# A change to a kernel

A Trainium2 kernel in Tile. Each change is traced through the code before it is run; then its result is given, and at the end why.

## The inputs

From the reference program:

~~~python
D_MODEL = 1024
BATCH = 1
SEQ = 256
DEPTH = 1
DEC_BATCH = 8
DEC_SEQ = 8
PAST_LEN = 1024
PAGE_SIZE = 128
MIX_WIDTH = D_MODEL
ATT_HEADS = 8
HEAD_DIM = 64
ATT_WIDTH = ATT_HEADS * HEAD_DIM
BLOCK = 256
TOPK = 3
QUERY_ROWS = 128
ROPE_THETA = 10000.0
SSM_HEADS = 8
SSM_HEAD_DIM = 64
SSM_INNER = SSM_HEADS * SSM_HEAD_DIM
SSM_GROUPS = 2
SSM_STATE = 128
CONV_W = 4
CONV_DIM = SSM_INNER + 2 * SSM_GROUPS * SSM_STATE
SSD_CHUNK = 128
IN_COLS = 3 * ATT_WIDTH + SSM_INNER + CONV_DIM + SSM_HEADS
MEM_LEN = 256
X_HEADS = 4
X_HEAD_DIM = 128
X_WIDTH = X_HEADS * X_HEAD_DIM
D_FF = 4 * D_MODEL
EPS = 1e-6
kernel_name = 'moba_ssd_parallel_hybrid_step'
~~~

The reference program's inputs, by name, type and shape:

~~~text
x_prompt: float32 [1, 256, 1024]
x_sample: float32 [8, 8, 1024]
mem_prompt: float32 [1, 256, 1024]
cache_k: float32 [1, 80, 128, 8, 64]
cache_v: float32 [1, 80, 128, 8, 64]
page_table: int32 [8, 8]
state_conv: float32 [1, 8, 3, 1024]
state_ssm: float32 [1, 8, 8, 64, 128]
cache_mem_k: float32 [1, 8, 256, 4, 128]
cache_mem_v: float32 [1, 8, 256, 4, 128]
ln_mix_g: float32 [1, 1024]
w_in: float32 [1, 1024, 3080]
q_norm_g: float32 [1, 64]
k_norm_g: float32 [1, 64]
conv_w: float32 [1, 4, 1024]
conv_b: float32 [1, 1024]
dt_bias: float32 [1, 8]
a_log: float32 [1, 8]
d_skip: float32 [1, 8]
ssm_norm_g: float32 [1, 512]
w_out: float32 [1, 1024, 1024]
ln_x_g: float32 [1, 1024]
ln_mem_g: float32 [1, 1024]
wq_x: float32 [1, 1024, 512]
wk_x: float32 [1, 1024, 512]
wv_x: float32 [1, 1024, 512]
qx_norm_g: float32 [1, 128]
kx_norm_g: float32 [1, 128]
wo_x: float32 [1, 512, 1024]
ln_mlp_g: float32 [1, 1024]
w_up: float32 [1, 1024, 4096]
w_down: float32 [1, 4096, 1024]
~~~

## The kernel

This version passes the check below. Parts that the changes do not touch are left out, as marked.

~~~python
from contextlib import ExitStack
import numpy as np
import concourse.bacc as bacc
import concourse.bass as bass
import concourse.tile as tile
from concourse import mybir
from concourse.bass_utils import run_bass_kernel_spmd
F32 = mybir.dt.float32
F32R = mybir.dt.float32r
I32 = mybir.dt.int32
AF = mybir.ActivationFunctionType
ALU = mybir.AluOpType
AX = mybir.AxisListType
P = 128
TP = 256
NB = 8
TS = 8
T = TP + NB * TS
NPAGE = 8
EPS = 1e-6
NEG = -1.0e30
MAGIC = float(0x5F3759DF)
CH = {}
# ... lines 24 to 28 left out
NCHUNK = _at
CST = {}
# ... lines 31 to 35 left out
NCST = _at
PRM = {}
# ... lines 38 to 41 left out
    PRM[_n] = (_at, _at + _c)
    _at += _c
NPRM = _at
NTMP = 12
NKV = 6
AHEAD = 2000
AHEAD2 = 400
def _constants():
    c = np.zeros((P, NCST), np.float32)
    i = np.arange(P)
    def put(name, a):
        lo, hi = CST[name]
        c[:, lo:hi] = a
# ... lines 55 to 59 left out
    bq, tq = (i % 32) // 16, i % 8
# ... lines 61 to 67 left out
    same = s[:, None] // TS == s[None, :] // TS
# ... lines 69 to 87 left out
    r = np.concatenate([np.tile(cos, (4, 1)), np.concatenate([-sin, sin, -sin, sin])], axis=1)
    return c, r.astype(np.float32)
def _rows(w):
    k, m = w.shape
    return w.reshape(k // P, P, m // P, P).transpose(2, 1, 0, 3)
def _layout(a):
# ... lines 94 to 118 left out
    def put(name, v):
        lo, hi = PRM[name]
        p[:, lo:hi] = v
    def cols(v):
        return v.reshape(-1, P).T
# ... lines 124 to 131 left out
    for n, s in (("qg", f["q_norm_g"][0]), ("kg", f["k_norm_g"][0])):
        put(n, np.tile(s, 2)[:, None])
        put(n + "s", np.tile(np.concatenate([s[32:], s[:32]]), 2)[:, None])
# ... lines 135 to 142 left out
_OUT = {"yT": (P, 8, T), "kT": (P, 4, T), "v": (T, 512), "conv": (P, 8, 27), "ssm_p": (P, 512),
        "ssm_s": (NB, P, 512), "mkT": (P, 4, 256), "mvo": (256, 512)}
def _body(tc, nc, I, O):
    V, A, G, S, PE = nc.vector, nc.scalar, nc.gpsimd, nc.sync, nc.tensor
    ctx = ExitStack()
    def pool(name, st=ctx, **kw):
        return st.enter_context(tc.tile_pool(name=name, bufs=1, **kw))
    uid = [0]
    def tl(pl, shape, tag, dt=F32, bufs=1):
        uid[0] += 1
        return pl.tile(shape, dt, tag=tag, name=f"{tag}_{uid[0]}", bufs=bufs)
    cp = pool("cst")
    wp = pool("wgt")
    bg = pool("big")
    tp_ = pool("tmp")
    psp = pool("ps", space=bass.MemoryType.PSUM)
    p1s = ExitStack()
    p1 = pool("p1", st=p1s, side="right")
    stA = ExitStack()
    sa = pool("sa", st=stA)
    def mm():
        return tl(psp, [P, 512], "mm", bufs=3)
    def ms():
        return tl(psp, [P, 512], "ms", bufs=3)
    def sc():
        return tl(psp, [P, 1024], "sc", bufs=1)
    def tm(n=512, dt=F32):
        return tl(tp_, [P, n], "t", dt, bufs=NTMP)
    def bigr():
        return tl(bg, [P, 8, T], "big", F32R, bufs=4)
    def bigf(shape=(P, 8, T)):
        return tl(bg, list(shape), "big", bufs=4)
    def kv(shape, dt=F32):
        return tl(p1, list(shape), "kv", dt, bufs=NKV)
    def pt_(shape):
        return tl(p1, list(shape), "p", bufs=4)
    def by_seq(ap):
        return ap.rearrange("p (b t) -> p b t", t=TS)
    def by_head(ap):
        return ap.rearrange("p (h q) -> p h q", q=64)
    prm = tl(cp, [P, NPRM], "prm")
    cst = tl(cp, [P, NCST], "cst")
    pt = tl(cp, [1, NB * NPAGE], "pt", I32)
    xT = bigf()
    raws = {}
    def load(i, ahead=True):
        with ExitStack() as st:
            if ahead:
                st.enter_context(tc.high_priority(offset=AHEAD))
            raws[i] = tl(wp, [P, 1024], "wr", bufs=4)
            S.dma_start(raws[i], I["w"][i])
    S.dma_start(prm, I["prm"])
    S.dma_start(xT[:, 0:2, :], I["xT"][:, 0:2, :])
    load(CH["q"], False)
    for h in range(1, 4):
        S.dma_start(xT[:, 2 * h:2 * h + 2, :], I["xT"][:, 2 * h:2 * h + 2, :])
    load(CH["q"] + 1, False)
    S.dma_start(cst, I["cst"])
    rc, rn = tm(264), tm(264)
# ... lines 202 to 204 left out
    def C(name):
        lo, hi = CST[name]
        return cst[:, lo:hi]
    def R(name):
        lo, hi = PRM[name]
        return prm[:, lo:hi]
    ident = C("ident")
    def transpose(out, in_):
        n = in_.shape[0]
        PE.transpose(out, in_, ident[:n, :n])
    def chunk(i):
        if i not in raws:
            load(i)
        raw = raws.pop(i)
        with tc.high_priority(offset=AHEAD2):
            hi = tl(wp, [P, 1024], "wh", F32R, bufs=3)
            A.activation(hi, raw, AF.Copy)
            lo = tl(wp, [P, 1024], "wl", F32R, bufs=3)
            V.tensor_tensor(lo, raw, hi, op=ALU.subtract)
        return hi, lo
    def gemm3(out, w, cols, xh, xl, start, stop):
        hi, lo = w
        PE.matmul(out, hi[:, cols], xh, start=start, stop=False)
        PE.matmul(out, hi[:, cols], xl, start=False, stop=False)
        PE.matmul(out, lo[:, cols], xh, start=False, stop=stop)
    def gemm_tile(i, xh, xl, n=T):
        ps = mm()
        w = chunk(i)
        for kt in range(8):
            gemm3(ps[:, :n], w, slice(kt * P, kt * P + P), xh[:, kt, :n], xl[:, kt, :n], kt == 0, kt == 7)
        return ps
    def rsqrt(out, x):
        t = tm(out.shape[-1])
        V.tensor_scalar(out.bitcast(I32), x.bitcast(I32), -0.5, MAGIC, op0=ALU.mult, op1=ALU.add)
        for _ in range(3):
            V.scalar_tensor_tensor(t, out, -0.5, out, op0=ALU.mult, op1=ALU.mult)
            V.tensor_tensor(t, t, x, op=ALU.mult)
            V.scalar_tensor_tensor(out, t, 1.5, out, op0=ALU.add, op1=ALU.mult)
    def square_sum(nps, g, x, sel, start, stop):
        n = x.shape[-1]
        sq = tm(n)
        A.activation(sq, x, AF.Square)
        PE.matmul(nps[32 * g:32 * g + 32, :n], sel, sq, start=start, stop=stop)
    def to_tokens(nps, n):
        s4 = tm(384)
        A.activation(s4[:, :n], nps[:, :n], AF.Copy)
        if n % P:
            G.memset(s4[:, n:], 0.0)
        tp = ms()
        nt = -(-n // P)
        for t in range(nt):
            transpose(tp[:, P * t:P * t + P], s4[:, P * t:P * t + P])
        return tp[:, :P * nt].rearrange("p (t r) -> p t r", r=P), nt
    def row_factor(rt, nps, n):
        tp, nt = to_tokens(nps, n)
        x = tm(nt)
        V.reduce_sum(x, tp[:, :, 0:P:32], axis=AX.X)
        V.tensor_scalar(x, x, 1.0 / 1024, EPS, op0=ALU.mult, op1=ALU.add)
        rsqrt(rt, x)
    def head_factor(f, nps, n, rows, r2, r):
        tp, nt = to_tokens(nps, n)
        w = f.shape[-1] // nt
        x = tm(nt * w)
        for t in range(nt):
            V.tensor_scalar(x[:, w * t:w * t + w], rows(tp[:, t, :]), r2[:, t:t + 1], EPS, op0=ALU.mult, op1=ALU.add)
        rsqrt(f, x)
        if r is not None:
            for t in range(nt):
                V.tensor_scalar(f[:, w * t:w * t + w], f[:, w * t:w * t + w], r[:, t:t + 1], None, op0=ALU.mult)
    def spread(cols, tiles):
        ps = ms()
        for i, t in enumerate(tiles):
            m = 64 if t == 2 else P
            transpose(ps[:, P * i:P * i + m], cols(t, m))
        return ps
    def row_spread(rt, n):
        rb = tl(p1, [P, T], "rb")
        ps = spread(lambda t, m: rt[:m, t:t + 1].broadcast_to((m, P)), range(-(-n // P)))
        A.activation(rb[:, :n], ps[:, :n], AF.Copy)
        return rb
    def split(h, l, x, kt, n, g):
        A.activation(h[:, kt, :n], x[:, kt, :], AF.Copy, scale=g)
        V.scalar_tensor_tensor(l[:, kt, :n], x[:, kt, :], g, h[:, kt, :n], op0=ALU.mult, op1=ALU.subtract)
# ... lines 288 to 309 left out
    kT = tl(p1, [P, 4, T], "kT")
    v_sb = tl(p1, [P, 3, 512], "v")
    def qk_tile(n, j, nps, ps=None):
# ... lines 313 to 320 left out
        fc, fs = fac[n]
        ro = kT[:, j, :] if n == "k" else tl(sa, [P, T], "ro", bufs=4)
        t2 = tm(T)
        for e, o, i, f in ((V, ro, u, fc), (G, t2, usw, fs)):
            e.tensor_tensor(o[:, :TP], i[:, :TP], f[:, :TP], op=ALU.mult)
            e.tensor_tensor(by_seq(o[:, TP:]), by_seq(i[:, TP:]), f[:, None, TP:].broadcast_to((P, NB, TS)), op=ALU.mult)
        V.tensor_tensor(ro, ro, t2, op=ALU.add)
        return ro
    def qk_factor(nps):
        f = tm(24)
        head_factor(f, nps, T, lambda a: a.rearrange("p (j c) -> p j c", c=32)[:, :, 0:2], r64, None)
        wide = []
        for t in range(3):
            w = tm()
            V.tensor_scalar(by_head(w), f[:, 8 * t:8 * t + 8, None].broadcast_to((P, 8, 64)), rt[:, t:t + 1], None, op0=ALU.mult)
            wide.append(w)
        return [spread(lambda t, m: wide[t][:m, P * j:P * j + P], range(3)) for j in range(4)]
    def q_done(ros, fac_ps):
        for j in range(4):
            ps = fac_ps[j]
            for h in range(2):
                a = slice(64 * h, 64 * h + 64)
                for b2 in range(2):
                    o = qs[a, j, :, 16 * b2 + 8 * h:16 * b2 + 8 * h + 8].rearrange("p (g b) t -> p g b t", b=2)[:, :, b2, :]
                    i0 = ros[j][a, TP:].rearrange("p (g b t) -> p g b t", b=2, t=TS)[:, :, b2, :]
                    i1 = ps[a, TP:T].rearrange("p (g b t) -> p g b t", b=2, t=TS)[:, :, b2, :]
                    V.tensor_tensor(o, i0, i1, op=ALU.mult)
                V.tensor_tensor(qz[a, j, h, :], ros[j][a, :TP], ps[a, :TP], op=ALU.mult)
    def k_done(fac_ps):
        for j in range(4):
            V.tensor_tensor(kT[:, j, :], kT[:, j, :], fac_ps[j][:, :T], op=ALU.mult)
        G.dma_start(O["kT"], kT)
    def v_part():
        pss = [mm() for _ in range(3)]
        for c in range(4):
            hi, lo = chunk(CH["v"] + c)
            for e in range(2):
                kt = 2 * c + e
                w = slice(512 * e, 512 * e + 512)
                for t in range(3):
                    m = P if t < 2 else 64
                    a = slice(t * P, t * P + m)
                    o = pss[t][:m, :]
                    PE.matmul(o, xh[:, kt, a], hi[:, w], start=kt == 0, stop=False)
                    PE.matmul(o, xh[:, kt, a], lo[:, w], start=False, stop=False)
                    PE.matmul(o, xl[:, kt, a], hi[:, w], start=False, stop=kt == 7)
        for t in range(3):
            m = P if t < 2 else 64
            A.activation(v_sb[:m, t, :], pss[t][:m, :], AF.Copy, scale=rt[:m, t:t + 1])
            G.dma_start(O["v"][t * P:t * P + m, :], v_sb[:m, t, :])
# ... lines 371 to 374 left out
    def dt_part():
        ps = ms()
        for kt in range(8):
            g = kt % 4
            PE.matmul(ps[32 * g:32 * g + 32, :T], wdt[:, kt, :], xT[:, kt, :], start=kt < 4, stop=kt >= 4)
        tp, _ = to_tokens(ps, T)
        raw = tm(24)
        V.reduce_sum(raw.rearrange("p (t h) -> p t h", t=3), tp.rearrange("p t (g c) -> p t c g", c=32)[:, :, 0:8, :], axis=AX.X)
        for t in range(3):
            c = slice(8 * t, 8 * t + 8)
            V.scalar_tensor_tensor(raw[:, c], raw[:, c], rt[:, t:t + 1], R("dt_bias"), op0=ALU.mult, op1=ALU.add)
        u = tm(24)
        A.activation(u, raw, AF.Abs)
        A.activation(u, u, AF.Exp, scale=-1.0)
        w = tm(24)
        V.tensor_scalar(w, u, 2.0, None, op0=ALU.add)
        V.reciprocal(w, w)
        V.tensor_tensor(u, u, w, op=ALU.mult)
        V.tensor_tensor(w, u, u, op=ALU.mult)
        p = tm(24)
        V.tensor_scalar(p, w, 1.0 / 17, None, op0=ALU.mult)
        for n in (15, 13, 11, 9, 7, 5, 3):
            V.scalar_tensor_tensor(p, p, 1.0 / n, w, op0=ALU.add, op1=ALU.mult)
        V.scalar_tensor_tensor(p, p, 1.0, u, op0=ALU.add, op1=ALU.mult)
        V.tensor_scalar(raw, raw, 0.0, None, op0=ALU.max)
        dt = tl(p1, [P, 24], "dt")
        V.scalar_tensor_tensor(dt, p, 2.0, raw, op0=ALU.mult, op1=ALU.add)
        ea = tm(8)
        A.activation(ea, R("a_log"), AF.Exp)
        da = tl(p1, [P, 24], "da")
        for t in range(3):
            V.scalar_tensor_tensor(da[:, 8 * t:8 * t + 8], dt[:, 8 * t:8 * t + 8], -1.0, ea, op0=ALU.mult, op1=ALU.mult)
        return dt, da
    def prompt_attn(j):
        av = ms()
        for h in range(2):
            o = mm()[:, 0:384]
            PE.matmul(o[:, 0:128], qz[:, j, h, 0:128], kT[:, j, 0:128], start=True, stop=True)
            PE.matmul(o[:, 128:384], qz[:, j, h, 128:256], kT[:, j, 0:256], start=True, stop=True)
            s = tm(384)
            V.tensor_tensor(s, o, C("cmask"), op=ALU.add)
            mx = tl(p1, [P, 2], "pmx", bufs=2)
            V.reduce_max(mx[:, 0:1], s[:, 0:128], axis=AX.X)
            V.reduce_max(mx[:, 1:2], s[:, 128:384], axis=AX.X)
            V.tensor_scalar(mx, mx, -0.125, None, op0=ALU.mult)
            sm = tl(p1, [P, 2], "psm", bufs=2)
            A.activation(s[:, 0:128], s[:, 0:128], AF.Exp, scale=0.125, bias=mx[:, 0:1], accum_out=sm[:, 0:1])
            A.activation(s[:, 128:384], s[:, 128:384], AF.Exp, scale=0.125, bias=mx[:, 1:2], accum_out=sm[:, 1:2])
            V.reciprocal(sm, sm)
            V.tensor_scalar(s[:, 0:128], s[:, 0:128], sm[:, 0:1], None, op0=ALU.mult)
            V.tensor_scalar(s[:, 128:384], s[:, 128:384], sm[:, 1:2], None, op0=ALU.mult)
            tp = ms()
            for e in range(3):
                transpose(tp[:, 128 * e:128 * e + 128], s[:, 128 * e:128 * e + 128])
            pT = tm(384)
            A.activation(pT, tp[:, 0:384], AF.Copy)
            c = slice(128 * j + 64 * h, 128 * j + 64 * h + 64)
            o = av[64 * h:64 * h + 64, :]
            PE.matmul(o[:, 0:256], v_sb[:, 0, c], pT[:, 0:256], start=True, stop=False)
            PE.matmul(o[:, 128:256], v_sb[:, 1, c], pT[:, 256:384], start=False, stop=True)
        V.tensor_copy(ay[:, j, 0:TP], av[:, 0:TP])
    last_page = []
    def pages(b):
        with ExitStack() as st:
            if last_page:
                st.enter_context(tc.issue_after(last_page[-1]))
            _, idx = nc.values_load_multi_w_load_instructions(
                pt[0:1, NPAGE * b:NPAGE * b + NPAGE], engines=[mybir.EngineType.SP], min_val=0,
                max_val=I["ckT"].shape[0] - 1,
                skip_runtime_bounds_check_because="the page table indexes the pool")
        def get(name, half):
            t = kv([P, 4, 512])
            for q in range(4):
                d = S.dma_start(t[:, q, :], I[name][bass.ds(idx[4 * half + q], 1)].rearrange("o p c -> p (o c)"))
                last_page.append(d.ins)
            return t
        return get
# ... lines 452 to 454 left out
        ps = sc()
# ... lines 456 to 468 left out
        return gets, ps, gs, m5
    def sample_attn(bp, gets, ps, gs, m5):
        b0 = 2 * bp
        ow = ms()
        for e in range(2):
            for j in range(4):
                PE.matmul(ow[32 * j:32 * j + 32, 0:64], qs[:, j, b0 + e, :], kT[:, j, TP:T], start=e == 0, stop=e == 1)
        po = tl(p1, [P, 64], "po", bufs=2)
        V.tensor_tensor(po, ow[:, 0:64], C("omask")[:, 64 * bp:64 * bp + 64], op=ALU.add)
        V.reduce_max(m5[:, 4:5], po, axis=AX.X)
        b5 = tl(p1, [P, 5], "b5", bufs=2)
        t1 = tl(p1, [P, 1], "t1", bufs=2)
        t4 = tl(p1, [P, 4], "t4", bufs=2)
        V.tensor_reduce(t1, gs, axis=AX.X, op=ALU.min)
        V.scalar_tensor_tensor(t4, gs, t1, C("idx"), op0=ALU.is_equal, op1=ALU.mult)
        V.reduce_max(t1, t4, axis=AX.X)
        V.tensor_scalar(b5[:, 0:4], t4, t1, NEG, op0=ALU.is_equal, op1=ALU.mult)
        G.memset(b5[:, 4:5], 0.0)
        V.tensor_tensor(m5, m5, b5, op=ALU.add)
        V.reduce_max(t1, m5, axis=AX.X)
        V.tensor_scalar(t1, t1, -0.125, None, op0=ALU.mult)
        V.tensor_scalar(b5, b5, t1, None, op0=ALU.add)
        sm = tl(p1, [P, 5], "sm", bufs=2)
        pr = pt_([P, 1088])
        pT = pt_([P, 9, P])
        for n in range(4):
            A.activation(pr[:, 256 * n:256 * n + 256], ps[:, 256 * n:256 * n + 256], AF.Exp, scale=0.125,
                         bias=b5[:, n:n + 1], accum_out=sm[:, n:n + 1])
            if n % 2 == 1:
                q = n // 2
                tp = ms()
                for e in range(4):
                    transpose(tp[:, 128 * e:128 * e + 128], pr[:, 512 * q + 128 * e:512 * q + 128 * e + 128])
                V.tensor_copy(pT[:, 4 * q:4 * q + 4, :], tp.rearrange("p (a b) -> p a b", b=P))
        A.activation(pr[:, 1024:1088], po, AF.Exp, scale=0.125, bias=b5[:, 4:5], accum_out=sm[:, 4:5])
        tp = ms()
        transpose(tp[:64, 0:128], pr[:, 1024:1088])
        A.activation(pT[:64, 8, :], tp[:64, 0:128], AF.Copy)
        rs = tl(p1, [P, 1], "rs", bufs=2)
        V.reduce_sum(rs, sm, axis=AX.X)
        V.reciprocal(rs, rs)
        yv = ms()
        for e in range(2):
            for half in range(2):
                vb = gets[e]("cv", half)
                for q in range(4):
                    for j in range(4):
                        PE.matmul(yv[32 * j:32 * j + 32, 128 * e:128 * e + 128], pT[:, 4 * half + q, 32 * j:32 * j + 32],
                                  vb[:, q, 128 * j:128 * j + 128], start=half == 0 and q == 0, stop=False)
            for j in range(4):
                PE.matmul(yv[32 * j:32 * j + 32, 128 * e:128 * e + 128], pT[:64, 8, 32 * j:32 * j + 32],
                          v_sb[:64, 2, 128 * j:128 * j + 128], start=False, stop=True)
        yn = tm(256)
        A.activation(yn, yv[:, 0:256], AF.Copy, scale=rs)
        tp = ms()
        for e in range(2):
            transpose(tp[:, 128 * e:128 * e + 128], yn[:, 128 * e:128 * e + 128])
        for h in range(2):
            a = slice(64 * h, 64 * h + 64)
            for e in range(2):
                o = ay[a, 0:4, TP + 16 * bp + 8 * e:TP + 16 * bp + 8 * e + 8]
# ... lines 530 to 545 left out
    stB = ExitStack()
    sb = pool("sb", st=stB, reuse_waits="tile")
    z = tl(sb, [P, 4, T], "z")
    def z_tile(j):
        ps = gemm_tile(CH["z"] + j, xh, xl)
        hz = tm(T)
        V.scalar_tensor_tensor(hz, ps[:, :T], 0.5, rb, op0=ALU.mult, op1=ALU.mult)
        th = tm(T)
        A.activation(th, hz, AF.Tanh)
        V.scalar_tensor_tensor(z[:, j, :], th, 1.0, hz, op0=ALU.add, op1=ALU.mult)
# ... lines 556 to 568 left out
        ps = gemm_tile(CH["xbc"] + m, xh, xl)
        raw = tm(347)
# ... lines 571 to 583 left out
        def smp(t):
            return t[:, 256:344].rearrange("p (b t) -> p b t", t=11)[:, :, 3:11]
        V.scalar_tensor_tensor(cv[:, m, :TP], th[:, :TP], 1.0, y[:, :TP], op0=ALU.add, op1=ALU.mult)
        V.scalar_tensor_tensor(by_seq(cv[:, m, TP:]), smp(th), 1.0, smp(y), op0=ALU.add, op1=ALU.mult)
    def ssd_tok(t):
        m = P if t < 2 else 64
        a = slice(t * P, t * P + m)
        ps = ms()
        for j in range(4):
            transpose(ps[:m, 128 * j:128 * j + 128], cv[:, j, a])
        xd = tm()
        V.tensor_tensor(by_head(xd[:m]), by_head(ps[:m]), dt[:m, 8 * t:8 * t + 8, None].broadcast_to((m, 8, 64)), op=ALU.mult)
        ps = ms()
        for g in range(2):
            transpose(ps[:m, 128 * g:128 * g + 128], cv[:, 4 + g, a])
        bt = tm(256)
        A.activation(bt[:m], ps[:m, 0:256], AF.Copy)
        return xd, bt
    def ssd_mix(t, tri, gt, n):
        a = slice(t * P, t * P + n)
        dat = da[:n, 8 * t:8 * t + 8]
        rr = pt_([P, 8, n])
        G.tensor_tensor(rr[:n], tri[:n, None, :].broadcast_to((n, 8, n)), dat[:, :, None].broadcast_to((n, 8, n)), op=ALU.mult)
        rf = rr.rearrange("p h l -> p (h l)")
        dec = pt_([P, 8, n])
        df = dec.rearrange("p h l -> p (h l)")
        for c in range(0, 8 * n, 512):
            sg = ms()
            PE.matmul(sg[:n, :], gt[:n, :n], rf[:n, c:c + 512], start=True, stop=True)
            A.activation(df[:n, c:c + 512], sg[:n, :], AF.Exp)
        gp = ms()
        for g in range(2):
            PE.matmul(gp[:n, n * g:n * g + n], cv[:, 4 + g, a], cv[:, 6 + g, a], start=True, stop=True)
        gm = tm(2 * n).rearrange("p (g l) -> p g l", g=2)
        V.tensor_tensor(gm[:n], gp[:n, 0:2 * n].rearrange("p (g l) -> p g l", g=2), tri[:n, None, :].broadcast_to((n, 2, n)), op=ALU.mult)
        tail = tm(8)
        if n == P:
            V.tensor_copy(tail, dec[:, :, n - 1])
        else:
            tp = ms()
            PE.matmul(tp[:n, 0:8], gt[:n, :n], dat, start=True, stop=True)
            A.activation(tail[:n], tp[:n, 0:8], AF.Exp)
        for g in range(2):
            V.tensor_tensor(rr[:n, 4 * g:4 * g + 4, :], dec[:n, 4 * g:4 * g + 4, :], gm[:n, g:g + 1, :].broadcast_to((n, 4, n)), op=ALU.mult)
        dab = None
        if t:
            dab = tm()
            G.tensor_copy(by_head(dab[:n]), dat[:, :, None].broadcast_to((n, 8, 64)))
        return a, rr, tail, dab
    def ssd_y(t, a, rr, xd, dab, tri, n, inter):
        for j in range(4):
            yp = ms()
            for h in range(2):
                PE.matmul(yp[64 * h:64 * h + 64, 0:n], xd[:n, 128 * j + 64 * h:128 * j + 64 * h + 64], rr[:n, 2 * j + h, :],
                          start=True, stop=True)
            o = ay[:, 4 + j, a]
            V.scalar_tensor_tensor(o, cv[:, j, a], R("d_skip")[:, j:j + 1], yp[:, 0:n], op0=ALU.mult, op1=ALU.add)
            if inter is None:
                continue
            ec = ms()
            PE.matmul(ec[:, 0:n], dab[:n, 128 * j:128 * j + 128], tri[:n, :n], start=True, stop=True)
            es = tm(n)
            A.activation(es, ec[:, 0:n], AF.Exp)
            V.tensor_tensor(es, es, inter(j), op=ALU.mult)
            V.tensor_tensor(o, o, es, op=ALU.add)
    def state_step(bt, xw, n):
        hp = ms()
        for g in range(2):
            PE.matmul(hp[:, 256 * g:256 * g + 256], bt[:n, 128 * g:128 * g + 128], xw[:n, 256 * g:256 * g + 256], start=True, stop=True)
        return hp
    def weigh(xd, tail, n):
        xw = tm()
        G.tensor_tensor(by_head(xw[:n]), by_head(xd[:n]), tail[:n, :, None].broadcast_to((n, 8, 64)), op=ALU.mult)
        return xw
    def ssd_prompt():
        h = None
        for t in range(2):
            xd, bt = ssd_tok(t)
            a, rr, tail, dab = ssd_mix(t, C("tri"), C("gt"), P)
            xw = weigh(xd, tail, P)
            if t == 0:
                hp = state_step(bt, xw, P)
                h = tm()
                A.activation(h, hp, AF.Copy)
                ssd_y(t, a, rr, xd, dab, C("tri"), P, None)
            else:
                def inter(j, h=h, a=a):
                    ip = ms()
                    PE.matmul(ip[:, 0:P], h[:, 128 * j:128 * j + 128], cv[:, 6 + j // 2, a], start=True, stop=True)
                    return ip[:, 0:P]
                ssd_y(t, a, rr, xd, dab, C("tri"), P, inter)
                hp = state_step(bt, xw, P)
                ep = ms()
                PE.matmul(ep[:, 0:8], C("ones"), da[:, 8 * t:8 * t + 8], start=True, stop=True)
                el = tm(8)
                A.activation(el, ep[:, 0:8], AF.Exp)
                h2 = tm()
                G.tensor_tensor(by_head(h2), by_head(h), el[:, :, None].broadcast_to((P, 8, 64)), op=ALU.mult)
                V.tensor_tensor(h2, h2, hp, op=ALU.add)
                G.dma_start(O["ssm_p"], h2)
    def ssd_sample():
        t, n = 2, 64
        xd, bt = ssd_tok(t)
        tri, gt = C("tri_s"), C("gt_s")
        a, rr, tail, dab = ssd_mix(t, tri, gt, n)
        cpd = tl(sb, [P, 2, NB, 32], "cpd")
        G.memset(cpd, 0.0)
        for g in range(2):
            for b in range(4):
                G.tensor_copy(cpd[:, g, b::4, 8 * b:8 * b + 8], by_seq(cv[:, 6 + g, TP:])[:, b::4, :])
        dbb = tm(64).rearrange("p (b h) -> p b h", b=NB)
        V.tensor_tensor(dbb[:n], C("bmask")[:n, :, None].broadcast_to((n, NB, 8)),
                        da[:n, None, 16:24].broadcast_to((n, NB, 8)), op=ALU.mult)
        ep = ms()
        PE.matmul(ep[:, 0:64], C("ones")[:n, :], dbb[:n].rearrange("p b h -> p (b h)"), start=True, stop=True)
        el = tm(64)
        A.activation(el, ep[:, 0:64], AF.Exp)
        yi = ms()
        h0s = []
        for half in range(2):
            h0 = kv([P, 4, 512])
            S.dma_start(h0, I["h0"][4 * half:4 * half + 4].rearrange("b p c -> p b c"))
            h0s.append(h0)
        for b4 in range(4):
            for g in range(2):
                for bg_ in range(2):
                    q = 2 * g + bg_
                    PE.matmul(yi[32 * q:32 * q + 32, 0:256], cpd[:, g, 4 * bg_ + b4, :], h0s[bg_][:, b4, 256 * g:256 * g + 256],
                              start=b4 == 0, stop=b4 == 3)
        ys = tm(256)
        A.activation(ys, yi[:, 0:256], AF.Copy)
        tp = ms()
        for i in range(2):
            transpose(tp[:, 128 * i:128 * i + 128], ys[:, 128 * i:128 * i + 128])
        yt = tm(256)
        V.tensor_copy(yt, tp[:, 0:256])
        def inter(j):
            g, i = j // 2, j % 2
            return yt[:, 128 * i + 64 * g:128 * i + 64 * g + 64]
        ssd_y(t, a, rr, xd, dab, tri, n, inter)
        xw = weigh(xd, tail, n)
        for b in range(NB):
            bm = tm(256)
            G.tensor_scalar(bm[:n], bt[:n], C("bmask")[:n, b:b + 1], None, op0=ALU.mult)
            hp = state_step(bm, xw, n)
            h2 = tm()
            G.tensor_tensor(by_head(h2), by_head(h0s[b // 4][:, b % 4, :]), el[:, 8 * b:8 * b + 8, None].broadcast_to((P, 8, 64)), op=ALU.mult)
            V.tensor_tensor(h2, h2, hp, op=ALU.add)
            G.dma_start(O["ssm_s"][b], h2)
    def gated_norm():
        gp = ms()
        for j in range(4):
            V.tensor_tensor(ay[:, 4 + j, :], ay[:, 4 + j, :], z[:, j, :], op=ALU.mult)
            square_sum(gp, j, ay[:, 4 + j, :], C("ones")[:, 0:32], True, True)
        f = tm(6)
        x = tm(6)
        tp, _ = to_tokens(gp, T)
        V.reduce_sum(x, tp[:, :, 0:P:32].rearrange("p t (g e) -> p t g e", e=2), axis=AX.X)
        V.tensor_scalar(x, x, 1.0 / 256, EPS, op0=ALU.mult, op1=ALU.add)
        rsqrt(f, x)
        for g in range(2):
            ps = spread(lambda t, m: f[:m, 2 * t + g:2 * t + g + 1].broadcast_to((m, P)), range(3))
            for j in (2 * g, 2 * g + 1):
                V.scalar_tensor_tensor(ay[:, 4 + j, :], ay[:, 4 + j, :], R("g_ssm")[:, j:j + 1], ps[:, :T], op0=ALU.mult, op1=ALU.mult)
# ... lines 748 to 762 left out
    def residual(m, ps, h, l, g, nps):
        V.tensor_tensor(xT[:, m, :], ps[:, :T], xT[:, m, :], op=ALU.add)
        if h is None:
            return
        split(h, l, xT, m, T, g[:, m:m + 1])
        square_sum(nps, m % 4, xT[:, m, :], C("ones")[:, 0:32], m < 4, m >= 4)
# ... lines 769 to 775 left out
    XS = 128.0 ** -0.5
    raw = kv([P, 2048])
    qx = raw[:, 0:1024].rearrange("p (h t) -> p h t", h=4)
    qxs = raw[:, 1024:2048].rearrange("p (h b c) -> p h b c", h=4, b=NB)
    G.memset(qxs, 0.0)
    us = tm(256).rearrange("p (h t) -> p h t", h=4)
    nps = ms()
    for h in range(4):
        ps = gemm_tile(CH["qx"] + h, x2h, x2l)
        square_sum(nps, h, ps[:, :T], C("ones")[:, 0:32], True, True)
        V.tensor_scalar(qx[:, h, :], ps[:, :TP], R("qxg"), None, op0=ALU.mult)
        V.tensor_scalar(us[:, h, :], ps[:, TP:T], R("qxg"), None, op0=ALU.mult)
    fq = tl(p1, [P, 12], "fq")
    head_factor(fq, nps, T, lambda a: a[:, 0:P:32], r128, rt2)
    for h in range(4):
        ps = spread(lambda t, m: fq[:m, 4 * t + h:4 * t + h + 1].broadcast_to((m, P)), (2,))
# ... lines 792 to 794 left out
    V.tensor_scalar(fx, fq, XS, None, op0=ALU.mult)
    oh, ol = bigr(), bigr()
    def softmax_rows(ps, mx, sm, p, scales):
        n = len(scales)
        V.reduce_max(mx[:, :n], ps.rearrange("p (a k) -> p a k", k=256), axis=AX.X)
        for e, s in enumerate(scales):
            V.tensor_scalar(mx[:, e:e + 1], mx[:, e:e + 1], s, -1.0, op0=ALU.mult, op1=ALU.mult)
        for e, s in enumerate(scales):
            c = slice(256 * e, 256 * e + 256)
            A.activation(p[:, c], ps[:, c], AF.Exp, scale=s, bias=mx[:, e:e + 1], accum_out=sm[:, e:e + 1])
        V.reciprocal(sm[:, :n], sm[:, :n])
        for e in range(n):
            c = slice(256 * e, 256 * e + 256)
            V.tensor_scalar(p[:, c], p[:, c], sm[:, e:e + 1], None, op0=ALU.mult)
    def cross_sample(g):
        ps = ms()
        for b in range(4):
            mk = kv([P, 1024])
            S.dma_start(mk, I["mk"][4 * g + b])
            for h in range(4):
                PE.matmul(ps[32 * h:32 * h + 32, 0:256], qxs[:, h, 4 * g + b, :], mk[:, 256 * h:256 * h + 256], start=b == 0, stop=b == 3)
        mx = tl(p1, [P, 2], "pmx", bufs=2)
        sm = tl(p1, [P, 2], "psm", bufs=2)
        p = tm(256)
        softmax_rows(ps[:, 0:256], mx, sm, p, [XS])
        tp = ms()
        for k in range(2):
            transpose(tp[:, 128 * k:128 * k + 128], p[:, 128 * k:128 * k + 128])
        pT = tm(256)
        A.activation(pT, tp[:, 0:256], AF.Copy)
        yv = ms()
        for b in range(4):
            vb = kv([P, 2, 512])
            S.dma_start(vb, I["mv"][4 * g + b].rearrange("p (k c) -> p k c", k=2))
            for k in range(2):
                for h in range(4):
                    PE.matmul(yv[32 * h:32 * h + 32, 128 * b:128 * b + 128], pT[:, 128 * k + 32 * h:128 * k + 32 * h + 32],
                              vb[:, k, 128 * h:128 * h + 128], start=k == 0, stop=k == 1)
        ys = tm()
        A.activation(ys, yv, AF.Copy)
        tp = ms()
        for b in range(4):
            transpose(tp[:, 128 * b:128 * b + 128], ys[:, 128 * b:128 * b + 128])
        for b in range(4):
            c = TP + 32 * g + 8 * b
# ... lines 840 to 861 left out
        ps = gemm_tile(CH["kx"] + h, mh, ml, 256)
# ... lines 863 to 867 left out
        ps = spread(lambda t, m: fm[:m, 4 * t + h:4 * t + h + 1].broadcast_to((m, P)), range(2))
        V.tensor_tensor(mkT[:, h, :], mkT[:, h, :], ps[:, :256], op=ALU.mult)
    G.dma_start(O["mkT"], mkT)
    def cross_scores(h):
        ps = ms()
        for q in range(2):
            PE.matmul(ps[:, 256 * q:256 * q + 256], qx[:, h, 128 * q:128 * q + 128], mkT[:, h, :], start=True, stop=True)
        mx = tl(p1, [P, 2], "pmx", bufs=2)
        sm = tl(p1, [P, 2], "psm", bufs=2)
        p = tm()
        softmax_rows(ps, mx, sm, p, [fx[:, 4 * q + h:4 * q + h + 1] for q in range(2)])
        tp = ms()
        for q in range(2):
            for k in range(2):
                transpose(tp[:, 256 * k + 128 * q:256 * k + 128 * q + 128], p[:, 256 * q + 128 * k:256 * q + 128 * k + 128])
        pT = tm()
        A.activation(pT, tp, AF.Copy)
        return pT
    pTs = [cross_scores(h) for h in range(4)]
    pss = [mm() for _ in range(2)]
    for c in range(4):
        hi, lo = chunk(CH["vx"] + c)
# ... lines 890 to 901 left out
        av = ms()
# ... lines 903 to 919 left out
    ps = spread(lambda t, m: rt3[:m, t:t + 1].broadcast_to((m, P)), range(3))
# ... lines 921 to 927 left out
        ps = gemm_tile(CH["up"] + m, x3h, x3l)
# ... lines 929 to 935 left out
        ps = mm()
# ... lines 937 to 959 left out
def kernel(**inputs):
    arrays = _layout(inputs)
    nc = bacc.Bacc("TRN2", target_bir_lowering=False, num_devices=1)
    ins = {k: nc.dram_tensor(k, a.shape, mybir.dt.from_np(a.dtype), kind="ExternalInput").ap() for k, a in arrays.items()}
    outs = {k: nc.dram_tensor("out_" + k, s, F32, kind="ExternalOutput").ap() for k, s in _OUT.items()}
    with tile.TileContext(nc) as tc:
        _body(tc, nc, ins, outs)
    r = run_bass_kernel_spmd(nc, [arrays], core_ids=[0])
    return _unlayout({k: np.asarray(r.results[0]["out_" + k]) for k in _OUT})
~~~

## The check

Each version is built for the chip and then run in the instruction-level simulator with its race detector on. The run must end, and the outputs must be finite and agree with the reference within bounds. A version can fail by a data race, a semaphore race, a deadlock, NaN or inf, wrong values, a read of memory that it has not written, or a refusal by the build. The simulator fills memory that was never written with NaN and refuses most reads of bytes that still belong to an earlier tile. Tile gives a tile its slot at its first write; tiles of one tag take their slots in the order in which the code first writes them, while other ready work may be reordered; a deadlock over slots is found when the kernel is built.

## Change 1, to the kernel above

~~~diff
--- before.py
+++ after.py
@@ -42,7 +42,9 @@
     PRM[_n] = (_at, _at + _c)
     _at += _c
 NPRM = _at
-NTMP = 12
+NT = 7
+NTQ = 3
+NTS = 4
 NKV = 6
 AHEAD = 2000
 AHEAD2 = 400
@@ -161,13 +163,21 @@
     stA = ExitStack()
     sa = pool("sa", st=stA)
     def mm():
-        return tl(psp, [P, 512], "mm", bufs=3)
+        return tl(psp, [P, 512], "mm", bufs=2)
     def ms():
-        return tl(psp, [P, 512], "ms", bufs=3)
+        return tl(psp, [P, 512], "ms", bufs=2)
+    def sa_ps():
+        return tl(psp, [P, 512], "as", bufs=2)
     def sc():
         return tl(psp, [P, 1024], "sc", bufs=1)
-    def tm(n=512, dt=F32):
-        return tl(tp_, [P, n], "t", dt, bufs=NTMP)
+    def tm(n, dt=F32):
+        return tl(tp_, [P, n], "t", dt, bufs=NT)
+    def tq(n=384):
+        return tl(tp_, [P, n], "tq", bufs=NTQ)
+    def ts(n=512):
+        return tl(tp_, [P, n], "ts", bufs=NTS)
+    def ti(n):
+        return tl(tp_, [P, n], "ti", bufs=16)
     def bigr():
         return tl(bg, [P, 8, T], "big", F32R, bufs=4)
     def bigf(shape=(P, 8, T)):
@@ -175,7 +185,7 @@
     def kv(shape, dt=F32):
         return tl(p1, list(shape), "kv", dt, bufs=NKV)
     def pt_(shape):
-        return tl(p1, list(shape), "p", bufs=4)
+        return tl(p1, list(shape), "p", bufs=3)
     def by_seq(ap):
         return ap.rearrange("p (b t) -> p b t", t=TS)
     def by_head(ap):
@@ -189,7 +199,7 @@
         with ExitStack() as st:
             if ahead:
                 st.enter_context(tc.high_priority(offset=AHEAD))
-            raws[i] = tl(wp, [P, 1024], "wr", bufs=4)
+            raws[i] = tl(wp, [P, 1024], "wr", bufs=3)
             S.dma_start(raws[i], I["w"][i])
     S.dma_start(prm, I["prm"])
     S.dma_start(xT[:, 0:2, :], I["xT"][:, 0:2, :])
@@ -234,7 +244,7 @@
             gemm3(ps[:, :n], w, slice(kt * P, kt * P + P), xh[:, kt, :n], xl[:, kt, :n], kt == 0, kt == 7)
         return ps
     def rsqrt(out, x):
-        t = tm(out.shape[-1])
+        t = ti(out.shape[-1])
         V.tensor_scalar(out.bitcast(I32), x.bitcast(I32), -0.5, MAGIC, op0=ALU.mult, op1=ALU.add)
         for _ in range(3):
             V.scalar_tensor_tensor(t, out, -0.5, out, op0=ALU.mult, op1=ALU.mult)
@@ -246,7 +256,7 @@
         A.activation(sq, x, AF.Square)
         PE.matmul(nps[32 * g:32 * g + 32, :n], sel, sq, start=start, stop=stop)
     def to_tokens(nps, n):
-        s4 = tm(384)
+        s4 = tq(384)
         A.activation(s4[:, :n], nps[:, :n], AF.Copy)
         if n % P:
             G.memset(s4[:, n:], 0.0)
@@ -257,14 +267,14 @@
         return tp[:, :P * nt].rearrange("p (t r) -> p t r", r=P), nt
     def row_factor(rt, nps, n):
         tp, nt = to_tokens(nps, n)
-        x = tm(nt)
+        x = ti(nt)
         V.reduce_sum(x, tp[:, :, 0:P:32], axis=AX.X)
         V.tensor_scalar(x, x, 1.0 / 1024, EPS, op0=ALU.mult, op1=ALU.add)
         rsqrt(rt, x)
     def head_factor(f, nps, n, rows, r2, r):
         tp, nt = to_tokens(nps, n)
         w = f.shape[-1] // nt
-        x = tm(nt * w)
+        x = ti(nt * w)
         for t in range(nt):
             V.tensor_scalar(x[:, w * t:w * t + w], rows(tp[:, t, :]), r2[:, t:t + 1], EPS, op0=ALU.mult, op1=ALU.add)
         rsqrt(f, x)
@@ -327,11 +337,11 @@
         V.tensor_tensor(ro, ro, t2, op=ALU.add)
         return ro
     def qk_factor(nps):
-        f = tm(24)
+        f = ti(24)
         head_factor(f, nps, T, lambda a: a.rearrange("p (j c) -> p j c", c=32)[:, :, 0:2], r64, None)
         wide = []
         for t in range(3):
-            w = tm()
+            w = ts()
             V.tensor_scalar(by_head(w), f[:, 8 * t:8 * t + 8, None].broadcast_to((P, 8, 64)), rt[:, t:t + 1], None, op0=ALU.mult)
             wide.append(w)
         return [spread(lambda t, m: wide[t][:m, P * j:P * j + P], range(3)) for j in range(4)]
@@ -351,7 +361,7 @@
             V.tensor_tensor(kT[:, j, :], kT[:, j, :], fac_ps[j][:, :T], op=ALU.mult)
         G.dma_start(O["kT"], kT)
     def v_part():
-        pss = [mm() for _ in range(3)]
+        pss = [mm(), mm(), ms()]
         for c in range(4):
             hi, lo = chunk(CH["v"] + c)
             for e in range(2):
@@ -378,20 +388,20 @@
             g = kt % 4
             PE.matmul(ps[32 * g:32 * g + 32, :T], wdt[:, kt, :], xT[:, kt, :], start=kt < 4, stop=kt >= 4)
         tp, _ = to_tokens(ps, T)
-        raw = tm(24)
+        raw = ti(24)
         V.reduce_sum(raw.rearrange("p (t h) -> p t h", t=3), tp.rearrange("p t (g c) -> p t c g", c=32)[:, :, 0:8, :], axis=AX.X)
         for t in range(3):
             c = slice(8 * t, 8 * t + 8)
             V.scalar_tensor_tensor(raw[:, c], raw[:, c], rt[:, t:t + 1], R("dt_bias"), op0=ALU.mult, op1=ALU.add)
-        u = tm(24)
+        u = ti(24)
         A.activation(u, raw, AF.Abs)
         A.activation(u, u, AF.Exp, scale=-1.0)
-        w = tm(24)
+        w = ti(24)
         V.tensor_scalar(w, u, 2.0, None, op0=ALU.add)
         V.reciprocal(w, w)
         V.tensor_tensor(u, u, w, op=ALU.mult)
         V.tensor_tensor(w, u, u, op=ALU.mult)
-        p = tm(24)
+        p = ti(24)
         V.tensor_scalar(p, w, 1.0 / 17, None, op0=ALU.mult)
         for n in (15, 13, 11, 9, 7, 5, 3):
             V.scalar_tensor_tensor(p, p, 1.0 / n, w, op0=ALU.add, op1=ALU.mult)
@@ -399,19 +409,19 @@
         V.tensor_scalar(raw, raw, 0.0, None, op0=ALU.max)
         dt = tl(p1, [P, 24], "dt")
         V.scalar_tensor_tensor(dt, p, 2.0, raw, op0=ALU.mult, op1=ALU.add)
-        ea = tm(8)
+        ea = ti(8)
         A.activation(ea, R("a_log"), AF.Exp)
         da = tl(p1, [P, 24], "da")
         for t in range(3):
             V.scalar_tensor_tensor(da[:, 8 * t:8 * t + 8], dt[:, 8 * t:8 * t + 8], -1.0, ea, op0=ALU.mult, op1=ALU.mult)
         return dt, da
     def prompt_attn(j):
-        av = ms()
+        pTs = []
         for h in range(2):
-            o = mm()[:, 0:384]
+            o = ms()[:, 0:384]
             PE.matmul(o[:, 0:128], qz[:, j, h, 0:128], kT[:, j, 0:128], start=True, stop=True)
             PE.matmul(o[:, 128:384], qz[:, j, h, 128:256], kT[:, j, 0:256], start=True, stop=True)
-            s = tm(384)
+            s = tq()
             V.tensor_tensor(s, o, C("cmask"), op=ALU.add)
             mx = tl(p1, [P, 2], "pmx", bufs=2)
             V.reduce_max(mx[:, 0:1], s[:, 0:128], axis=AX.X)
@@ -426,12 +436,14 @@
             tp = ms()
             for e in range(3):
                 transpose(tp[:, 128 * e:128 * e + 128], s[:, 128 * e:128 * e + 128])
-            pT = tm(384)
+            pT = tq()
             A.activation(pT, tp[:, 0:384], AF.Copy)
-            c = slice(128 * j + 64 * h, 128 * j + 64 * h + 64)
-            o = av[64 * h:64 * h + 64, :]
-            PE.matmul(o[:, 0:256], v_sb[:, 0, c], pT[:, 0:256], start=True, stop=False)
-            PE.matmul(o[:, 128:256], v_sb[:, 1, c], pT[:, 256:384], start=False, stop=True)
+            pTs.append(pT)
+        av = ms()
+        for n, c0, c1, v0 in ((0, 0, 256, 0), (1, 128, 256, 256)):
+            for h in range(2):
+                c = slice(128 * j + 64 * h, 128 * j + 64 * h + 64)
+                PE.matmul(av[64 * h:64 * h + 64, c0:c1], v_sb[:, n, c], pTs[h][:, v0:v0 + c1 - c0], start=n == 0, stop=n == 1)
         V.tensor_copy(ay[:, j, 0:TP], av[:, 0:TP])
     last_page = []
     def pages(b):
@@ -469,7 +481,7 @@
         return gets, ps, gs, m5
     def sample_attn(bp, gets, ps, gs, m5):
         b0 = 2 * bp
-        ow = ms()
+        ow = sa_ps()
         for e in range(2):
             for j in range(4):
                 PE.matmul(ow[32 * j:32 * j + 32, 0:64], qs[:, j, b0 + e, :], kT[:, j, TP:T], start=e == 0, stop=e == 1)
@@ -496,18 +508,18 @@
                          bias=b5[:, n:n + 1], accum_out=sm[:, n:n + 1])
             if n % 2 == 1:
                 q = n // 2
-                tp = ms()
+                tp = sa_ps()
                 for e in range(4):
                     transpose(tp[:, 128 * e:128 * e + 128], pr[:, 512 * q + 128 * e:512 * q + 128 * e + 128])
                 V.tensor_copy(pT[:, 4 * q:4 * q + 4, :], tp.rearrange("p (a b) -> p a b", b=P))
         A.activation(pr[:, 1024:1088], po, AF.Exp, scale=0.125, bias=b5[:, 4:5], accum_out=sm[:, 4:5])
-        tp = ms()
+        tp = sa_ps()
         transpose(tp[:64, 0:128], pr[:, 1024:1088])
         A.activation(pT[:64, 8, :], tp[:64, 0:128], AF.Copy)
         rs = tl(p1, [P, 1], "rs", bufs=2)
         V.reduce_sum(rs, sm, axis=AX.X)
         V.reciprocal(rs, rs)
-        yv = ms()
+        yv = sa_ps()
         for e in range(2):
             for half in range(2):
                 vb = gets[e]("cv", half)
@@ -518,9 +530,9 @@
             for j in range(4):
                 PE.matmul(yv[32 * j:32 * j + 32, 128 * e:128 * e + 128], pT[:64, 8, 32 * j:32 * j + 32],
                           v_sb[:64, 2, 128 * j:128 * j + 128], start=False, stop=True)
-        yn = tm(256)
+        yn = tl(p1, [P, 256], "yn")
         A.activation(yn, yv[:, 0:256], AF.Copy, scale=rs)
-        tp = ms()
+        tp = sa_ps()
         for e in range(2):
             transpose(tp[:, 128 * e:128 * e + 128], yn[:, 128 * e:128 * e + 128])
         for h in range(2):
@@ -591,21 +603,21 @@
         ps = ms()
         for j in range(4):
             transpose(ps[:m, 128 * j:128 * j + 128], cv[:, j, a])
-        xd = tm()
+        xd = ts()
         V.tensor_tensor(by_head(xd[:m]), by_head(ps[:m]), dt[:m, 8 * t:8 * t + 8, None].broadcast_to((m, 8, 64)), op=ALU.mult)
         ps = ms()
         for g in range(2):
             transpose(ps[:m, 128 * g:128 * g + 128], cv[:, 4 + g, a])
-        bt = tm(256)
+        bt = ts(256)
         A.activation(bt[:m], ps[:m, 0:256], AF.Copy)
         return xd, bt
     def ssd_mix(t, tri, gt, n):
         a = slice(t * P, t * P + n)
         dat = da[:n, 8 * t:8 * t + 8]
-        rr = pt_([P, 8, n])
+        rr = tl(sb, [P, 8, n], "rr", bufs=2)
         G.tensor_tensor(rr[:n], tri[:n, None, :].broadcast_to((n, 8, n)), dat[:, :, None].broadcast_to((n, 8, n)), op=ALU.mult)
         rf = rr.rearrange("p h l -> p (h l)")
-        dec = pt_([P, 8, n])
+        dec = tl(sb, [P, 8, n], "rr", bufs=2)
         df = dec.rearrange("p h l -> p (h l)")
         for c in range(0, 8 * n, 512):
             sg = ms()
@@ -614,9 +626,9 @@
         gp = ms()
         for g in range(2):
             PE.matmul(gp[:n, n * g:n * g + n], cv[:, 4 + g, a], cv[:, 6 + g, a], start=True, stop=True)
-        gm = tm(2 * n).rearrange("p (g l) -> p g l", g=2)
+        gm = ts(2 * n).rearrange("p (g l) -> p g l", g=2)
         V.tensor_tensor(gm[:n], gp[:n, 0:2 * n].rearrange("p (g l) -> p g l", g=2), tri[:n, None, :].broadcast_to((n, 2, n)), op=ALU.mult)
-        tail = tm(8)
+        tail = ti(8)
         if n == P:
             V.tensor_copy(tail, dec[:, :, n - 1])
         else:
@@ -627,7 +639,7 @@
             V.tensor_tensor(rr[:n, 4 * g:4 * g + 4, :], dec[:n, 4 * g:4 * g + 4, :], gm[:n, g:g + 1, :].broadcast_to((n, 4, n)), op=ALU.mult)
         dab = None
         if t:
-            dab = tm()
+            dab = ts()
             G.tensor_copy(by_head(dab[:n]), dat[:, :, None].broadcast_to((n, 8, 64)))
         return a, rr, tail, dab
     def ssd_y(t, a, rr, xd, dab, tri, n, inter):
@@ -642,7 +654,7 @@
                 continue
             ec = ms()
             PE.matmul(ec[:, 0:n], dab[:n, 128 * j:128 * j + 128], tri[:n, :n], start=True, stop=True)
-            es = tm(n)
+            es = ts(n)
             A.activation(es, ec[:, 0:n], AF.Exp)
             V.tensor_tensor(es, es, inter(j), op=ALU.mult)
             V.tensor_tensor(o, o, es, op=ALU.add)
@@ -652,7 +664,7 @@
             PE.matmul(hp[:, 256 * g:256 * g + 256], bt[:n, 128 * g:128 * g + 128], xw[:n, 256 * g:256 * g + 256], start=True, stop=True)
         return hp
     def weigh(xd, tail, n):
-        xw = tm()
+        xw = ts()
         G.tensor_tensor(by_head(xw[:n]), by_head(xd[:n]), tail[:n, :, None].broadcast_to((n, 8, 64)), op=ALU.mult)
         return xw
     def ssd_prompt():
@@ -663,7 +675,7 @@
             xw = weigh(xd, tail, P)
             if t == 0:
                 hp = state_step(bt, xw, P)
-                h = tm()
+                h = tl(sb, [P, 512], "hst")
                 A.activation(h, hp, AF.Copy)
                 ssd_y(t, a, rr, xd, dab, C("tri"), P, None)
             else:
@@ -675,9 +687,9 @@
                 hp = state_step(bt, xw, P)
                 ep = ms()
                 PE.matmul(ep[:, 0:8], C("ones"), da[:, 8 * t:8 * t + 8], start=True, stop=True)
-                el = tm(8)
+                el = ti(8)
                 A.activation(el, ep[:, 0:8], AF.Exp)
-                h2 = tm()
+                h2 = ts()
                 G.tensor_tensor(by_head(h2), by_head(h), el[:, :, None].broadcast_to((P, 8, 64)), op=ALU.mult)
                 V.tensor_tensor(h2, h2, hp, op=ALU.add)
                 G.dma_start(O["ssm_p"], h2)
@@ -686,17 +698,17 @@
         xd, bt = ssd_tok(t)
         tri, gt = C("tri_s"), C("gt_s")
         a, rr, tail, dab = ssd_mix(t, tri, gt, n)
-        cpd = tl(sb, [P, 2, NB, 32], "cpd")
+        cpd = ts().rearrange("p (g b c) -> p g b c", g=2, b=NB)
         G.memset(cpd, 0.0)
         for g in range(2):
             for b in range(4):
                 G.tensor_copy(cpd[:, g, b::4, 8 * b:8 * b + 8], by_seq(cv[:, 6 + g, TP:])[:, b::4, :])
-        dbb = tm(64).rearrange("p (b h) -> p b h", b=NB)
+        dbb = ts(64).rearrange("p (b h) -> p b h", b=NB)
         V.tensor_tensor(dbb[:n], C("bmask")[:n, :, None].broadcast_to((n, NB, 8)),
                         da[:n, None, 16:24].broadcast_to((n, NB, 8)), op=ALU.mult)
         ep = ms()
         PE.matmul(ep[:, 0:64], C("ones")[:n, :], dbb[:n].rearrange("p b h -> p (b h)"), start=True, stop=True)
-        el = tm(64)
+        el = ts(64)
         A.activation(el, ep[:, 0:64], AF.Exp)
         yi = ms()
         h0s = []
@@ -710,12 +722,12 @@
                     q = 2 * g + bg_
                     PE.matmul(yi[32 * q:32 * q + 32, 0:256], cpd[:, g, 4 * bg_ + b4, :], h0s[bg_][:, b4, 256 * g:256 * g + 256],
                               start=b4 == 0, stop=b4 == 3)
-        ys = tm(256)
+        ys = ts(256)
         A.activation(ys, yi[:, 0:256], AF.Copy)
         tp = ms()
         for i in range(2):
             transpose(tp[:, 128 * i:128 * i + 128], ys[:, 128 * i:128 * i + 128])
-        yt = tm(256)
+        yt = ts(256)
         V.tensor_copy(yt, tp[:, 0:256])
         def inter(j):
             g, i = j // 2, j % 2
@@ -723,10 +735,10 @@
         ssd_y(t, a, rr, xd, dab, tri, n, inter)
         xw = weigh(xd, tail, n)
         for b in range(NB):
-            bm = tm(256)
+            bm = ts(256)
             G.tensor_scalar(bm[:n], bt[:n], C("bmask")[:n, b:b + 1], None, op0=ALU.mult)
             hp = state_step(bm, xw, n)
-            h2 = tm()
+            h2 = ts()
             G.tensor_tensor(by_head(h2), by_head(h0s[b // 4][:, b % 4, :]), el[:, 8 * b:8 * b + 8, None].broadcast_to((P, 8, 64)), op=ALU.mult)
             V.tensor_tensor(h2, h2, hp, op=ALU.add)
             G.dma_start(O["ssm_s"][b], h2)
@@ -735,8 +747,8 @@
         for j in range(4):
             V.tensor_tensor(ay[:, 4 + j, :], ay[:, 4 + j, :], z[:, j, :], op=ALU.mult)
             square_sum(gp, j, ay[:, 4 + j, :], C("ones")[:, 0:32], True, True)
-        f = tm(6)
-        x = tm(6)
+        f = ti(6)
+        x = ti(6)
         tp, _ = to_tokens(gp, T)
         V.reduce_sum(x, tp[:, :, 0:P:32].rearrange("p t (g e) -> p t g e", e=2), axis=AX.X)
         V.tensor_scalar(x, x, 1.0 / 256, EPS, op0=ALU.mult, op1=ALU.add)
@@ -778,7 +790,7 @@
     qx = raw[:, 0:1024].rearrange("p (h t) -> p h t", h=4)
     qxs = raw[:, 1024:2048].rearrange("p (h b c) -> p h b c", h=4, b=NB)
     G.memset(qxs, 0.0)
-    us = tm(256).rearrange("p (h t) -> p h t", h=4)
+    us = tl(p1, [P, 256], "yn").rearrange("p (h t) -> p h t", h=4)
     nps = ms()
     for h in range(4):
         ps = gemm_tile(CH["qx"] + h, x2h, x2l)
@@ -815,12 +827,12 @@
                 PE.matmul(ps[32 * h:32 * h + 32, 0:256], qxs[:, h, 4 * g + b, :], mk[:, 256 * h:256 * h + 256], start=b == 0, stop=b == 3)
         mx = tl(p1, [P, 2], "pmx", bufs=2)
         sm = tl(p1, [P, 2], "psm", bufs=2)
-        p = tm(256)
+        p = ts(256)
         softmax_rows(ps[:, 0:256], mx, sm, p, [XS])
         tp = ms()
         for k in range(2):
             transpose(tp[:, 128 * k:128 * k + 128], p[:, 128 * k:128 * k + 128])
-        pT = tm(256)
+        pT = ts(256)
         A.activation(pT, tp[:, 0:256], AF.Copy)
         yv = ms()
         for b in range(4):
@@ -830,7 +842,7 @@
                 for h in range(4):
                     PE.matmul(yv[32 * h:32 * h + 32, 128 * b:128 * b + 128], pT[:, 128 * k + 32 * h:128 * k + 32 * h + 32],
                               vb[:, k, 128 * h:128 * h + 128], start=k == 0, stop=k == 1)
-        ys = tm()
+        ys = ts()
         A.activation(ys, yv, AF.Copy)
         tp = ms()
         for b in range(4):
@@ -874,13 +886,13 @@
             PE.matmul(ps[:, 256 * q:256 * q + 256], qx[:, h, 128 * q:128 * q + 128], mkT[:, h, :], start=True, stop=True)
         mx = tl(p1, [P, 2], "pmx", bufs=2)
         sm = tl(p1, [P, 2], "psm", bufs=2)
-        p = tm()
+        p = ts()
         softmax_rows(ps, mx, sm, p, [fx[:, 4 * q + h:4 * q + h + 1] for q in range(2)])
         tp = ms()
         for q in range(2):
             for k in range(2):
                 transpose(tp[:, 256 * k + 128 * q:256 * k + 128 * q + 128], p[:, 256 * q + 128 * k:256 * q + 128 * k + 128])
-        pT = tm()
+        pT = ts()
         A.activation(pT, tp, AF.Copy)
         return pT
     pTs = [cross_scores(h) for h in range(4)]
~~~

### Trace

1. The diff, hunk by hunk.
- Constants: `NTMP = 12` becomes `NT = 7`, `NTQ = 3`, `NTS = 4`.
- Allocators: `mm` and `ms` go from 3 to 2 slots. New PSUM tag "as" has 2. `tm` keeps tag "t" with 7 slots and loses its default width. New SBUF tags are "tq" (3), "ts" (4) and "ti" (16).
- `pt_` goes 4 to 3, and "wr" 4 to 3.
- `rsqrt`, `row_factor`, `head_factor`, `dt_part`, `gated_norm`: small tiles move to "ti". `to_tokens` moves to "tq".
- `qk_factor`: `f` to "ti", three `wide` tiles to "ts".
- `v_part`: third accumulator moves to "ms".
- `prompt_attn`: scores from `ms`, `s` and `pT` from "tq", the `av` matmuls after both heads.
- `sample_attn`: PSUM tiles to "as", `yn` to its own tag.
- SSD: `rr` and `dec` to a 2-slot tag in `sb`; `xd`, `bt`, `gm`, `dab`, `es`, `xw`, `h2`, `cpd`, `dbb`, `ys`, `yt`, `bm` to "ts"; `h` to tag "hst"; `el` to "ti" in the prompt and "ts" in the sample part.
- Cross attention: `us` to "yn"; `p`, `pT`, `ys` to "ts".

2. PSUM room. "mm" 2 banks, "ms" 2, "as" 2, and "sc" of `[P, 1024]` fp32 is 4096 bytes, 2 banks. The total is 8, which is what the Trainium skill's PSUM page gives per partition. This closes.

3. SBUF room. Previously "t" held 12 × 2048 = 24,576 bytes. Now "ts" is 4 × 2048 = 8192, "tq" 3 × 1536 = 4608, "t" 7 tiles whose largest printed request is 347 fp32, and "ti" 16 small tiles. "p" loses one slot of 4608 bytes and "wr" one of 4096, while `sb` gains 8192 for "rr". Full totals rest on lines left out, so no sum is formed.

4. `v_part` takes `[mm(), mm(), ms()]`. Each tile is a `[P, 512]` bank, and its three-matmul accumulation starts at `kt == 0` and stops at `kt == 7`. All three remain distinct live banks, so this closes.

5. `qk_factor` makes four spreads in "ms", now with two slots. Does the third hang? Spread 2 needs spread 0's release; that comes from `q_done` or `k_done` at j = 0, which reads only `fac_ps[0]` and already written tiles. Those VectorE reads are independent of spread 2, so they can go ahead. `wide` takes 3 of the 4 "ts" slots and nothing new in "ts" is needed before the spreads. No cycle.

6. `prompt_attn`. "tq" first writes run s0, pT0, s1, pT1. `s0` is done after its transposes; pT0, s1 and pT1 then fit in three slots. "ms" runs o0, tp0, o1, tp1, av, each freed by its evacuation. For `av`, n = 0 starts partitions 0–63 (h = 0) then 64–127 (h = 1). The PSUM page says the start flag clears only the written quadrants of the bank, so the two heads do not disturb each other, and n = 1 adds on columns 128–255. The values are kept.

7. "rr" in `ssd_mix`: `rr` and `dec` fill both slots at t = 0. At t = 1 the new `rr` takes the slot of `dec`, free after the `gm` product and the `tail` copy; the new `dec` takes the old `rr`, free after `ssd_y` at t = 0. No cycle from this tag alone.

8. "ts" in `ssd_prompt`, t = 0. First writes: `xd`, `bt`, `gm`, `xw`. `dab` is None and `inter` is None, so there is no `es`. `gm` dies at the `rr` product; `state_step` ends `bt` and `xw`; `ssd_y` ends `xd`. All four slots come free.

9. "ts" in `ssd_prompt`, t = 1. First writes: `xd`, `bt`, `gm`, `dab` fill four slots. `xw = weigh(xd, tail, P)` stands before the branch and takes the slot of `gm`. The live set on entering `ssd_y` is:
- `xd`, read by the `yp` matmuls up to j = 3;
- `dab`, read by the `ec` matmuls up to j = 3;
- `bt` and `xw`, read by `hp = state_step(bt, xw, P)` after `ssd_y`.
The next "ts" tile is `es = ts(n)` at j = 0. Which of the four can be released before it is written?

10. Follow "ms" at j = 0, in code order: yp0, ec0, ip0, then yp1. yp0 is consumed by the write of `o` and freed. ec0 is freed only by `A.activation(es, ec[:, 0:n], AF.Exp)`, which writes `es`. ip0 goes into the other slot and is freed only by the product with `es`. So both "ms" slots are held by tiles that await `es`, and yp1 cannot be placed. `xd` therefore stays live, as does `dab`, which needs ec1 to ec3. `bt` and `xw` need hp, an "ms" tile whose first write follows all of them.

11. Could reordering escape this? The first writes within "ms" keep code order, so hp and yp1 cannot pass ec0 and ip0. `es` cannot take a slot in "ts", because every occupant's last reader lies behind `es`. The cycle is `es` → slot of `xd`/`dab`/`bt`/`xw` → yp1/ec1/hp → "ms" slot of ec0 or ip0 → `es`. It depends on no timing. Under the old code `es` came from the 12-slot "t" tag, so these four live tiles left room.

12. `ssd_sample`, briefly. `xd`, `bt`, `gm`, `dab`, then `cpd` in the slot of `gm`; `dbb` then finds `xd`, `bt`, `dab`, `cpd` live. `cpd` is freed by the `yi` matmuls, but `yi` follows `ep` in "ms", and `ep` reads `dbb`. This is a second cycle. Even past it, `ys` would meet `xd`, `bt`, `dab` and `el`.

13. Cross attention: `cross_scores` runs for four heads and keeps four `pT` tiles in "ts", while each head also needs a `p`. At head 3, pT0, pT1, pT2 and p3 fill four slots, and pT3 is written from `tp` after the transposes of p3, so it fits. The code that reads them is partly left out.

14. Weighing: step 9 to 11 gives a certain circular wait on "ts" with 4 slots, backed by "ms" with 2; step 12 gives another of the same kind. The PSUM total closes, and the values in the rewritten `prompt_attn` hold. A space refusal cannot be summed from the printed lines and looks unlikely. The forecast is a slot deadlock, found when the kernel is built.

Verdict before the run: it deadlocks (chance of passing: 3 in 100).

### Result

The version deadlocked.

~~~text
DeadlockException: Deadlock detected!
Tile wh_541_3010 (needed by I-3011, InstActivation from kernel.py::231) is waiting for a slot of tag 'wh' of pool 'wgt' (bufs=3); all of that tag's slots are held by wh_526_2899, wh_531_2936, wh_536_2973.
Tile wr_555_3119 (needed by I-3120, InstDMACopy from kernel.py::203) is waiting for a slot of tag 'wr' of pool 'wgt' (bufs=3); all of that tag's slots are held by wr_540_3008, wr_545_3045, wr_550_3082.
Tile mm_534_2970 (needed by I-2977, InstMatmult from kernel.py::237) is waiting for a slot of tag 'mm' of pool 'ps' (bufs=2); all of that tag's slots are held by mm_524_2896, mm_529_2933.
Tile ts_429_2576 (needed by I-2577, InstActivation from kernel.py::658) is waiting for a slot of tag 'ts' of pool 'tmp' (bufs=4); all of that tag's slots are held by ts_415_2541, ts_417_2546, ts_425_2566, ts_426_2568.
Tile ms_431_2582 (needed by I-2583, InstMatmult from kernel.py::649) is waiting for a slot of tag 'ms' of pool 'ps' (bufs=2); all of that tag's slots are held by ms_428_2574, ms_430_2578.
Tile kv_609_3437 (needed by I-3438, InstDMACopy from kernel.py::825) is waiting for a slot of tag 'kv' of pool 'p1' (bufs=6); all of that tag's slots are held by kv_464_2677, kv_465_2679, kv_570_3216, kv_606_3419, kv_607_3425, kv_608_3431.
If the tiles on a line above must be live at the same time, raise bufs= for their tag or give some of them another tag.
  line 977, in kernel: with tile.TileContext(nc) as tc:
~~~

## Trying a fix

Steps 9 to 11 found it: `ts_429` is `es`, the holders `ts_415`, `ts_417`, `ts_425`, `ts_426` are `xd`, `bt`, `dab`, `xw`, and `ms_428`, `ms_430` block `ms_431`. Step 12's tiles have the same fault; all five small ones fit tag "t".

~~~diff
--- before.py
+++ after.py
@@ -655,5 +655,5 @@
             ec = ms()
             PE.matmul(ec[:, 0:n], dab[:n, 128 * j:128 * j + 128], tri[:n, :n], start=True, stop=True)
-            es = ts(n)
+            es = tm(n)
             A.activation(es, ec[:, 0:n], AF.Exp)
             V.tensor_tensor(es, es, inter(j), op=ALU.mult)
@@ -704,10 +704,10 @@
             for b in range(4):
                 G.tensor_copy(cpd[:, g, b::4, 8 * b:8 * b + 8], by_seq(cv[:, 6 + g, TP:])[:, b::4, :])
-        dbb = ts(64).rearrange("p (b h) -> p b h", b=NB)
+        dbb = tm(64).rearrange("p (b h) -> p b h", b=NB)
         V.tensor_tensor(dbb[:n], C("bmask")[:n, :, None].broadcast_to((n, NB, 8)),
                         da[:n, None, 16:24].broadcast_to((n, NB, 8)), op=ALU.mult)
         ep = ms()
         PE.matmul(ep[:, 0:64], C("ones")[:n, :], dbb[:n].rearrange("p b h -> p (b h)"), start=True, stop=True)
-        el = ts(64)
+        el = tm(64)
         A.activation(el, ep[:, 0:64], AF.Exp)
         yi = ms()
@@ -723,10 +723,10 @@
                     PE.matmul(yi[32 * q:32 * q + 32, 0:256], cpd[:, g, 4 * bg_ + b4, :], h0s[bg_][:, b4, 256 * g:256 * g + 256],
                               start=b4 == 0, stop=b4 == 3)
-        ys = ts(256)
+        ys = tm(256)
         A.activation(ys, yi[:, 0:256], AF.Copy)
         tp = ms()
         for i in range(2):
             transpose(tp[:, 128 * i:128 * i + 128], ys[:, 128 * i:128 * i + 128])
-        yt = ts(256)
+        yt = tm(256)
         V.tensor_copy(yt, tp[:, 0:256])
         def inter(j):
~~~

In code order "ts" now peaks at four: `xd`, `bt`, `dab`, `xw` in the prompt, and `xd`, `bt`, `dab`, `cpd` in the sample part. Tag "t" holds at most `el`, `yt` and `es` there, of seven slots, and its 347-column slot does not grow, so no byte is added. What stays open is the SBUF total, and left-out code that may meet the smaller "ms", "mm" or "ts" counts, above all where four `pT` tiles are live. Chance of passing: 72 in 100.

The patched version passed the check.

The run confirms that the five moves together pass the check, space included; the patched version was not run on a chip. No run tested a hunk alone, so the need for moves in `ssd_sample` rests on step 12, and that step does not make all four necessary. Once `dbb` and `el` are out of "ts", the `yi` matmuls free the slot of `cpd`, and `ys` and then `yt` could use it in turn; the fix's remark that step 12's tiles have the same fault goes too far for these two. The patch cures the fault, and gives up part of the split: these tiles share tag "t" with the projection temporaries again. A tag of its own in `sb` for `es` is another place to mend, which would add bytes.

## Why change 1 failed

The rule that decides it comes from the message and from the fixed first-write order of a tag: a tile waits for a slot until some holder's last use has run, and the wait never ends when the last uses of all the holders themselves wait, directly or through any tag, for the waiting tile. In the kernel before the change `es` came from the 12-slot tag "t", and "ms" had three slots. The message's "wh", "wr", "mm" and "kv" lines are likely consequences.

On a chip. The build stops while the instructions are being ordered, so no program exists and nothing reaches a chip.

The trace in hindsight. Steps 9 to 11 decided it and hold. Step 12's second cycle, in `ssd_sample`, was not reached in the failing run; the patched version does not have it, because `dbb`, `el`, `ys` and `yt` leave "ts". Step 3 formed no space total because of left-out lines; the patched version, which adds no byte, fits. Step 5's claim that the eager spreads do not hang agrees with the message, which names no such tile. Step 13 rests partly on left-out readers; the patched version keeps its tiles in "ts" and passed.

To carry over. When a shared tag is split into smaller ones, list for each new tile the live tiles in its tag and ask whether they fill every slot while the last uses of all of them wait for that tile, directly or through a second tag (here PSUM "ms"). A last use that merely stands later in the code does no harm if it can run without that tile.
